# A change to a kernel

A Trainium2 kernel in Tile. Each change is traced through the code before it is run; then its result is given, and at the end why.

## The inputs

From the reference program:

~~~python
D_MODEL = 1024
BATCH = 1
SEQ = 512
DEPTH = 2
GROUP_WIDTH = D_MODEL // 4
MIX_WIDTH = 4 * GROUP_WIDTH
FOX_HEADS = 4
FOX_HEAD_DIM = GROUP_WIDTH // FOX_HEADS
Q_BLOCK = 128
GLA_HEADS = 4
GLA_DV = GROUP_WIDTH // GLA_HEADS
GLA_DK = GLA_DV // 2
GLA_GATE_RANK = 16
GLA_GATE_TAU = 16.0
GLA_CHUNK = 64
MLA_HEADS = 4
MLA_NOPE_DIM = 64
MLA_ROPE_DIM = 32
MLA_V_DIM = GROUP_WIDTH // MLA_HEADS
MLA_Q_LORA = 256
MLA_KV_LORA = 128
ROPE_THETA = 10000.0
SSM_D_INNER = GROUP_WIDTH
SSM_HEAD_DIM = 64
SSM_HEADS = SSM_D_INNER // SSM_HEAD_DIM
SSM_GROUPS = 2
SSM_STATE = 128
SSM_CONV = 4
SSM_CHUNK = 128
SSM_CONV_DIM = SSM_D_INNER + 2 * SSM_GROUPS * SSM_STATE
FFN_HIDDEN = -(-8 * D_MODEL // (3 * 256)) * 256
EPS = 1e-6
IN_COLS = sum(IN_SPLITS)
kernel_name = "hybrid_fox_gla_mla_ssd_block"
~~~

The reference program's inputs, by name, type and shape:

~~~text
x: float32 [1, 512, 1024]
positions: int32 [1, 512]
norm1: float32 [2, 1024]
w_in: float32 [2, 1024, 3000]
fox_f_bias: float32 [2, 4]
gla_gate_w2: float32 [2, 16, 128]
gla_gate_b: float32 [2, 128]
gla_out_norm: float32 [2, 64]
mla_q_norm: float32 [2, 256]
mla_w_uq: float32 [2, 256, 384]
mla_kv_norm: float32 [2, 128]
mla_w_ukv: float32 [2, 128, 512]
ssm_conv_w: float32 [2, 4, 768]
ssm_conv_b: float32 [2, 768]
ssm_dt_bias: float32 [2, 4]
ssm_A_log: float32 [2, 4]
ssm_D: float32 [2, 4]
ssm_norm: float32 [2, 256]
w_out: float32 [2, 1024, 1024]
norm2: float32 [2, 1024]
w_gate: float32 [2, 1024, 2816]
w_up: float32 [2, 1024, 2816]
w_down: float32 [2, 2816, 1024]
final_norm: float32 [1024]
~~~

## The kernel

This version passes the check below. Parts that the changes do not touch are left out, as marked.

~~~python
import numpy as np
import concourse.bass as bass
import concourse.tile as tile
from concourse import mybir
AF = mybir.ActivationFunctionType
ALU = mybir.AluOpType
F32 = mybir.dt.float32
F32R = mybir.dt.float32r
I32 = mybir.dt.int32
PSUM = bass.MemoryType.PSUM
P = 128
T = 512
NB = T // P
D = 1024
KC = D // P
HID = 2816
HC = HID // P
EPS = 1e-6
FQ, FK, FV, FF = 0, 256, 512, 768
GQ, GK, GV, GR, GG = 772, 900, 1028, 1284, 1540
MCQ, MCKV, MKR = 1556, 1812, 1940
SZ, SXBC, SDT = 1972, 2228, 2996
# ... lines 23 to 37 stand in the diff
    c = np.zeros((P, 2), np.float32)
    d = np.arange(P) % 32
    c[:, 0] = _rope_inv()[d % 16]
    c[:, 1] = np.where(d < 16, -1.0, 1.0)
# ... lines 42 to 51 left out
def trunk(tc, I, out, depth=2, dbg=None):
    nc = tc.nc
    PE, V, S, G = nc.tensor, nc.vector, nc.scalar, nc.gpsimd
    def blk(i, n=P):
        return slice(i * n, (i + 1) * n)
    from contextlib import ExitStack
    with ExitStack() as es:
        pool = lambda name, bufs=1, **k: es.enter_context(tc.tile_pool(name=name, bufs=bufs, **k))
        cp = pool("const")
        xp = pool("resid")
        ap = pool("act", bufs=8)
        wp = pool("weights", bufs=3)
        sp = pool("small", bufs=1)
# ... lines 65 to 68 left out
        def ps_proj(name):
            return pj.tile([P, T], F32, tag="pj", name=name)
        def ps_mix(name):
            return pm.tile([P, T], F32, tag="pm", name=name)
        def ps_acc(name):
            return pa.tile([P, T], F32, tag="pa", name=name)
        def tmp(tag, name, cols=T, dt=F32, parts=P):
            return mp.tile([parts, cols], dt, tag=tag, bufs=RINGS[tag], name=name)
# ... lines 77 to 84 left out
        for src, r0 in (("norm1", 0), ("norm2", 16)):
# ... lines 86 to 88 left out
        col = lambda i: pcn[:, i:i + 1] if i < 32 else pcv[:, i - 32:i - 31]
        ones = cp.tile([P, P], F32, name="ones")
        V.memset(ones, 1.0)
        onec = ones[:, 0:1]
        ident = cp.tile([P, P], F32, name="ident")
        G.affine_select(ident, ones, pattern=[[-1, P]], compare_op=ALU.is_equal, fill=0.0, base=0,
                        channel_multiplier=1)
        pps = ps_mix("pps")
        for _ in range(WARM):
# ... lines 98 to 102 left out
        G.affine_select(tri, ones, pattern=[[1, P]], compare_op=ALU.is_ge, fill=0.0, base=0,
                        channel_multiplier=-1)
# ... lines 105 to 107 left out
        G.affine_select(maskT, zeros, pattern=[[1, P]], compare_op=ALU.is_ge, fill=NEG, base=0,
                        channel_multiplier=-1)
        maskA = cp.tile([P, T], F32, name="maskA")
        V.memset(maskA, 0.0)
        G.affine_select(maskA[:, 384:512], zeros, pattern=[[-1, P]], compare_op=ALU.is_ge, fill=-NEG, base=0,
                        channel_multiplier=1)
        ones_h = cp.tile([P, P], F32, name="ones_h")
        V.memset(ones_h, 0.0)
        V.memset(ones_h[0:64, 0:64], 1.0)
        V.memset(ones_h[64:128, 64:128], 1.0)
# ... lines 118 to 126 stand in the diff
                            ident[0:40, 36 + h:37 + h].broadcast_to((40, P)), op=ALU.add)
        def load_vectors():
            prow = tmp("f", "prow", P)
            for r0, src in ((0, I["ssm_conv_w"].rearrange("l t (k p) -> (l t k) p", p=P)),
# ... lines 131 to 144 left out
        for i, nm in enumerate(("fox_f_bias", "ssm_dt_bias", "ssm_A_log", "ssm_D")):
            nc.gpsimd.dma_start(bc[:, :, 4 * i:4 * i + 4], I[nm].unsqueeze(0).broadcast_to((P, 2, 4)))
        rc = cp.tile([P, 2], F32, name="rc")
# ... lines 148 to 181 left out
        class Weights:
            def __init__(self):
                self.queue, self.ready, self.n = [], [], 0
            def add(self, load, nk, ncol, pack=None):
                self.queue.append((load, nk, ncol, pack))
            def fetch(self):
# ... lines 188 to 201 stand in the diff
                        V.tensor_tensor(dst(lo), src(raw), dst(h.bitcast(F32)), op=ALU.subtract)
                    nk, ncol = pack_shape[nk, ncol]
                    n = nk * ncol
                self.ready.append(tuple(t[:, :n].rearrange("p (k c) -> p k c", k=nk) for t in (h, lo)))
            def prefetch(self, n):
                while self.queue and len(self.ready) < n:
                    self.fetch()
            def get(self):
                self.prefetch(AHEAD + 1)
                return self.ready.pop(0)
        W = Weights()
        pack_shape = {(2, 384): (2, 512), (1, 512): (1, 512)}
        def add_block(*srcs):
            nk = sum(s.shape[0] for s in srcs) // P
            def load(v, raw):
                k = 0
                for s in srcs:
                    n = s.shape[0] // P
                    nc.sync.dma_start(v[:, k:k + n, :], s.rearrange("(k p) c -> p k c", p=P))
                    k += n
            W.add(load, nk, srcs[0].shape[1])
# ... lines 223 to 230 left out
        def add_mla(l):
# ... lines 232 to 235 left out
            dst = lambda i: (lambda t: t[:, blk(i, 256)].rearrange("p (h c) -> p h c", h=4))
            src = lambda i: (lambda t: t[:, :512].rearrange("p (h c) -> p h c", h=4)[:, :, blk(i, 64)])
            W.add(lambda v, raw: nc.sync.dma_start(raw[:, :512], I["mla_w_ukv"][l]), 1, 512,
                  [(dst(i), src(i)) for i in range(2)])
        def layer_weights(l):
            win, wout = I["w_in"][l], I["w_out"][l]
            cols = lambda c0: add_block(win[:, c0:c0 + P])
# ... lines 243 to 261 stand in the diff
                for j in range(j0, j1):
                    add_block(I["w_gate"][l][:, blk(j)])
                    add_block(I["w_up"][l][:, blk(j)])
                for m in range(KC):
# ... lines 266 to 276 stand in the diff
            return last
        def prod_tok(ps, parts, b):
            n = len(parts)
            for k, ((ah, al), wh, wl) in enumerate(parts):
                PE.matmul(ps, lhsT=ah[:, blk(b)], rhs=wh, start=k == 0, stop=False)
                PE.matmul(ps, lhsT=ah[:, blk(b)], rhs=wl, start=False, stop=False)
                PE.matmul(ps, lhsT=al[:, blk(b)], rhs=wh, start=False, stop=k == n - 1)
        def rsqrt(ps, n, tag, name, r=None):
            v, t = tmp(tag, f"{name}v"), tmp(tag, f"{name}t")
            r = tmp(tag, f"{name}r") if r is None else r
            V.tensor_scalar(v, ps, 1.0 / n, EPS, op0=ALU.mult, op1=ALU.add)
            S.activation(t, v, AF.Ln)
            S.activation(r, t, AF.Exp, scale=-0.5)
            S.activation(t, r, AF.Square)
# ... lines 291 to 299 stand in the diff
            V.tensor_tensor(t, r, r, op=ALU.mult)
            V.scalar_tensor_tensor(v, t, -0.5, v, op0=ALU.mult, op1=ALU.mult)
            V.scalar_tensor_tensor(r, v, 1.5, r, op0=ALU.add, op1=ALU.mult)
            return r
        class Norm:
            def __init__(self, g0, name):
                self.g0, self.name, self.act = g0, name, []
            def chunk(self, k, src=None):
                name, g = self.name, col(self.g0 + k)
                src = xT[k] if src is None else src
                ah = ap.tile([P, T], F32R, tag="ah", name=f"{name}h{k}")
                al = ap.tile([P, T], F32R, tag="al", name=f"{name}l{k}")
                S.activation(ah, src, AF.Copy, scale=g)
                V.scalar_tensor_tensor(al, src, g, ah.bitcast(F32), op0=ALU.mult, op1=ALU.subtract)
# ... lines 314 to 320 stand in the diff
                    S.activation(sq, xT[k], AF.Square)
                    (V if k == KC - 1 else G).tensor_tensor(self.acc, self.acc, sq, op=ALU.add)
            def columns(self):
                self.ps = ps_mix(f"{self.name}ms")
                for b in range(NB):
                    PE.matmul(self.ps[:, b:b + 1], lhsT=self.acc[:, blk(b)], rhs=onec, start=True, stop=True)
                self.col = rsqrt_col(self.ps[:, 0:4], self.name)
            def spread(self):
                dg = tmp("f", f"{self.name}dg")
                V.tensor_tensor(dg.rearrange("p (b t) -> p b t", b=NB), ident.unsqueeze(1).broadcast_to((P, NB, P)),
                                self.col.unsqueeze(2).broadcast_to((P, NB, P)), op=ALU.mult)
                ps = ps_mix(f"{self.name}sp")
                PE.matmul(ps, lhsT=ones, rhs=dg, start=True, stop=True)
                r = sp.tile([P, T], F32, tag="rn", name=f"{self.name}r")
                S.copy(r, ps)
                return r
            def first_two(self, pa_, pb_, split=KC - 1):
                wa, wb = W.get(), W.get()
                for ks in (range(split), range(split, KC)):
                    for ps, w in ((pa_, wa), (pb_, wb)):
                        last = prod(ps, w, self.act, ks=ks)
                with tc.issue_after(last.ins):
                    self.columns()
                return self.spread()
        def mix_tile(name):
            return tmp("m", f"{name}mix")
        def mix_operand(src, name):
            h = ap.tile([P, T], F32R, tag="ah", name=f"{name}mh")
            lo = ap.tile([P, T], F32R, tag="al", name=f"{name}ml")
            S.copy(h, src)
            V.tensor_tensor(lo, src, h.bitcast(F32), op=ALU.subtract)
            return h, lo
        def joint_gates(l, sm, res):
# ... lines 354 to 359 left out
            y, e, s, s2, p, spl, a, csum, tot = (j(n) for n in ("y", "e", "s", "q", "p", "sp", "a", "cs", "tot"))
# ... lines 361 to 382 left out
            for b in (1, 2):
                V.tensor_tensor(pre[:, b, :], pre[:, b - 1, :], tot[:, b, 0:4], op=ALU.add)
            V.tensor_tensor(csum[:, 1:4, 0:4], csum[:, 1:4, 0:4], pre, op=ALU.add)
            yield
            pr = ps_mix(f"jr{l}")
            for b in range(NB):
                PE.transpose(pr[0:8, blk(b)], csum[:, b, :], ident)
# ... lines 390 to 403 stand in the diff
            S.activation(dec, dec, AF.Exp)
            V.tensor_tensor(dec, dec, spl[:, :, 4:8], op=ALU.mult)
            etot = sp.tile([P, 4, 4], F32, tag="jet", name=f"jet{l}")
            S.activation(etot, tot[:, :, 4:8], AF.Exp)
            lt = lambda nm: tmp("l", f"{nm}{l}")
            xdt, xdc, bt, st = ([lt(f"{nm}{i}") for i in range(2)] for nm in ("xdt", "xdc", "bt", "st"))
# ... lines 410 to 426 left out
            for b in range(3):
# ... lines 428 to 433 left out
                else:
                    for h in range(4):
                        V.scalar_tensor_tensor(sv[b][:, blk(h, 64)], sv[b - 1][:, blk(h, 64)], etot[:, b, h:h + 1],
                                               ps[:, blk(h, 64)], op0=ALU.mult, op1=ALU.add)
            yield
            for g in range(2):
                sc = ps_mix(f"sc{l}_{g}")
# ... lines 441 to 457 stand in the diff
                    for b in range(NB):
                        S.activation(w[:, b, :], w[:, b, :], AF.Exp, bias=ncs[:, b, h:h + 1])
                    V.tensor_tensor(wf, wf, scs, op=ALU.mult)
                    yield
# ... lines 462 to 480 stand in the diff
            w2 = sp.tile([48, P], F32, tag="w2", name=f"w2{l}")
            nc.gpsimd.dma_start(w2[32:48], I["gla_gate_w2"][l])
            pg = ps_mix(f"gg{l}")
            PE.matmul(pg, lhsT=w2[32:48], rhs=sm[32:48, :], start=True, stop=True)
            b2 = col(92 + l)
            mn, e = tmp("g", f"gmn{l}"), tmp("g", f"ge{l}")
            V.tensor_scalar(mn, pg, b2, 0.0, op0=ALU.add, op1=ALU.min)
            S.activation(e, pg, AF.Abs, bias=b2)
            S.activation(e, e, AF.Exp, scale=-1.0)
# ... lines 490 to 497 stand in the diff
            c16 = lambda t: t.rearrange("p (c t) -> p c t", c=16)
            G8, G16 = c8(Gc), c16(Gc)
            dl, ek = tmp("g", f"gdl{l}"), tmp("g", f"gek{l}")
# ... lines 501 to 507 stand in the diff
            G.tensor_tensor(eq, eq, q, op=ALU.mult)
            yield
            pk = ps_mix(f"gk{l}")
            for b in range(NB):
                PE.transpose(pk[:, blk(b)], ek[:, blk(b)], ident)
            kt = tmp("at", f"gkt{l}")
            S.copy(kt, pk)
            d, e32 = tmp("g", f"gd{l}"), tmp("g", f"ge32{l}")
            V.tensor_tensor(c8(d), G8, G8[:, :, 31:32].broadcast_to((P, 8, 64)), op=ALU.subtract)
            S.activation(c8(e32)[:, :, 0:32], c8(d)[:, :, 0:32], AF.Exp, scale=-1.0 / TAU)
            S.activation(c8(e32)[:, :, 32:64], c8(d)[:, :, 32:64], AF.Exp, scale=1.0 / TAU)
            d2, eqd, ekd = tmp("g", f"gd2{l}"), tmp("g", f"geqd{l}"), tmp("g", f"gekd{l}")
            V.tensor_tensor(c16(d2), G16, G16[:, :, 15:16].broadcast_to((P, 16, 32)), op=ALU.subtract)
            S.activation(eqd, d2, AF.Exp, scale=1.0 / TAU)
# ... lines 522 to 528 stand in the diff
                for t, src, ed, half in ((qs, q, eqd, second), (ks, k, ekd, first)):
                    G.memset(t, 0.0)
                    V.tensor_tensor(half(t, 0), half(src, a), half(e32, a), op=ALU.mult)
                    V.tensor_tensor(first(t, 32), first(src, a), first(ed, a), op=ALU.mult)
                    V.tensor_tensor(second(t, 64), second(src, a), second(ed, a), op=ALU.mult)
                return qs, ks
            st = [None]
            for c in range(7):
# ... lines 537 to 542 left out
                if c:
                    V.scalar_tensor_tensor(s, st[-1], eg[:, c:c + 1], ps[:, 0:64], op0=ALU.mult, op1=ALU.add)
                else:
                    V.tensor_copy(s, ps[:, 0:64])
                st.append(s)
                if c % 2:
# ... lines 549 to 555 stand in the diff
                    pt = ps_mix(f"ga{l}_{h}")
                    for c in range(8):
                        hp = 64 * (c % 2)
                        PE.matmul(pt[hp:hp + 64, blk(c // 2, 64)], lhsT=ks[:, blk(c, 64)], rhs=qs[:, blk(c, 64)],
                                  start=True, stop=True)
                    at = tmp("at", f"gat{l}_{h}")
                    G.memset(at, 0.0)
                    at = at.rearrange("p (b i) -> p b i", b=4)
                    for hf in range(2):
                        sl = blk(hf, 64)
                        V.copy_predicated(at[sl, :, sl], gmask[sl].unsqueeze(1).broadcast_to((64, 4, 64)),
                                          pt[sl, 0:256].rearrange("p (c i) -> p c i", c=4))
# ... lines 568 to 592 stand in the diff
                                       accum_out=mx[:, 0:1])
                S.activation(s[:, :n], s[:, :n], AF.Exp, scale=-1.0, bias=mx[:, 0:1], accum_out=mx[:, 1:2])
                V.reciprocal(mx[:, 1:2], mx[:, 1:2])
                V.tensor_scalar(s[:, :n], s[:, :n], mx[:, 1:2], None, op0=ALU.mult)
                return s
            def back(h, qb, s, o):
                n, u = (qb + 1) * P, f"{nm}{l}_{h}_{qb}"
                pt = ps_mix(f"pt{u}")
                for kb in range(qb + 1):
                    PE.transpose(pt[:, blk(kb)], s[:, blk(kb)], ident)
                t = tmp("at", f"at{u}")
# ... lines 604 to 646 stand in the diff
            def start(self, gen, rate=1):
                self.act.append((gen, rate))
            def step(self):
                for item in list(self.act):
                    for _ in range(item[1]):
                        if next(item[0], self) is self:
                            self.act.remove(item)
                            break
            def drain(self, *gens):
                while any(g in [a[0] for a in self.act] for g in gens):
                    self.step()
        R = Runner()
        xT = [xp.tile([P, T], F32, name=f"xT{k}") for k in range(KC)]
# ... lines 660 to 665 left out
        for half in range(2):
# ... lines 667 to 683 left out
        norm.col = rsqrt_col(ssq[:, 0], "n1_0")
        r = norm.spread()
        for l in range(depth):
# ... lines 687 to 690 left out
            rcol = norm.col
            ps = ps_proj(f"sm{l}")
            prod(ps, W.get(), act)
            sm = sp.tile([P, T], F32, tag="sm", name=f"sm{l}")
            V.tensor_tensor(sm, ps, r, op=ALU.mult)
            gates = {}
            R.start(joint_gates(l, sm, gates))
            rg, fr = [], []
            for j in range(10):
# ... lines 700 to 707 left out
                else:
                    c = tmp("f", f"cv{l}_{j}")
                    V.tensor_tensor(c, ps, r, op=ALU.mult)
                    wc = lambda t: col(32 + l * 24 + t * 6 + j - 4)
# ... lines 712 to 718 stand in the diff
            with tc.issue_after(silu.ins):
                S.preload_act_table_set(ACT_SET)
            mix_a = {"s": [], "g": []}
            Gl = []
            def behind(gen):
                for i in range(99):
                    with tc.issue_after(silu.ins):
# ... lines 726 to 732 stand in the diff
            def plain(tag, name, scale=1.0):
                ps = ps_proj(f"{name}{l}")
                prod(ps, W.get(), act)
                t = tmp(tag, f"{name}t{l}")
                V.scalar_tensor_tensor(t, ps, scale, r, op0=ALU.mult, op1=ALU.mult)
                R.step()
                return t
            def tokens(tag):
                v = [tmp(tag, f"{tag}{l}_{i}") for i in range(2)]
                ws = [W.get(), W.get()]
                parts = [(act[k], ws[k // 4][0][:, k % 4, :], ws[k // 4][1][:, k % 4, :]) for k in range(KC)]
                for b in range(NB):
                    ps = ps_proj(f"{tag}p{l}_{b}")[:, 0:256]
                    prod_tok(ps, parts, b)
                    S.activation(v[b // 2][:, blk(b % 2, 256)], ps, AF.Copy, scale=rcol[:, b:b + 1])
# ... lines 748 to 783 stand in the diff
                ps = ps_proj(f"uq{l}_{hd}")
                prod(ps, wq, lat["q"], c0=hd * P)
                t = tmp("b", f"mqh{l}_{hd}")
                V.scalar_tensor_tensor(t, ps, -(96.0 ** -0.5), cs, op0=ALU.mult, op1=ALU.mult)
                mqh.append(t)
                if hd % 2:
                    R.step()
            wk = W.get()
            mkh = [tmp("b", f"mkh{l}_{hd}") for hd in range(4)]
# ... lines 793 to 799 left out
            V.tensor_tensor(x[64:128], sm[64:128], cs[64:128], op=ALU.mult)
            S.copy(x2[64:96], x[96:128])
            with tc.issue_after(last.ins):
                V.tensor_tensor(mkh[0][64:96], x[64:96], x2[64:96], op=ALU.add)
# ... lines 804 to 820 stand in the diff
                    m = 2 * i + c
                    ps = ps_proj(f"oa{l}_{m}")
# ... lines 823 to 829 stand in the diff
                    w = W.get()
                    for c in range(4):
                        m = 4 * i + c
                        ps = (ps_mix if nm == "m" else ps_proj)(f"o{nm}{l}_{m}")
                        prod(ps, w, ops, c0=c * P)
# ... lines 835 to 840 left out
            last_layer = l == depth - 1
            norm = None if last_layer else Norm((l + 1) * 8, f"n1_{l + 1}")
            r = None
            for j0, j1 in HID_PARTS:
                us = []
                for j in range(j0, j1):
# ... lines 847 to 859 left out
                    S.copy(uh, t)
                    V.tensor_tensor(ul, t, uh.bitcast(F32), op=ALU.subtract)
                    us.append((uh, ul))
# ... lines 863 to 904 stand in the diff
def kernel(**inputs):
    import concourse.bacc as bacc
    from concourse.bass_utils import run_bass_kernel_spmd
# ... lines 908 to 910 left out
    I = {}
    for n in _INS + ["rope_const"]:
        a = arrays[f"in_{n}_dram"]
        I[n] = nc.dram_tensor(f"in_{n}_dram", a.shape, mybir.dt.from_np(a.dtype), kind="ExternalInput").ap()
# ... lines 915 to 919 left out
~~~

## The check

Each version is built for the chip and then run in the instruction-level simulator with its race detector on. The run must end, and the outputs must be finite and agree with the reference within bounds. A version can fail by a data race, a semaphore race, a deadlock, NaN or inf, wrong values, a read of memory that it has not written, or a refusal by the build. The simulator fills memory that was never written with NaN and refuses most reads of bytes that still belong to an earlier tile. Tile gives a tile its slot at its first write; tiles of one tag take their slots in the order in which the code first writes them, while other ready work may be reordered; a deadlock over slots is found when the kernel is built.

## Change 1, to the kernel above

~~~diff
--- before.py
+++ after.py
@@ -23,15 +23,14 @@
 NEG = -1.0e30
 TAU = 16.0
 AHEAD = 2
+RAWS, PARTS = 2, 3
 LOOKAHEAD = 2
 RATE_F, RATE_M, RATE_S, RATE_G = 2, 2, 1, 2
 WARM = 12
 FRONT_COLS = (GR, GR + 128, SZ, SZ + 128) + tuple(SXBC + 128 * j for j in range(6))
-RINGS = dict(a=8, b=8, l=8, m=4, gv=2, fv=2, gg=1, gq=1, as_=3, at=2, g=5, f=6)
+RINGS = dict(a=8, b=8, c=8, l=8, rg=2, m=2, gv=2, fv=2, as_=3, at=2, g=3, f=6)
 ACT_SET = "natural_log_exp_and_others"
 HID_PARTS = ((0, 8), (8, 15), (15, 22))
-def on_pool(i):
-    return False
 def _rope_inv():
     return np.float32(10000.0) ** (-(np.arange(16, dtype=np.float32) / np.float32(16.0)))
 def _consts():
@@ -118,9 +117,6 @@
         gmask = cp.tile([P, 64], I32, name="gmask")
         for half in range(2):
             V.tensor_copy(gmask[blk(half, 64)], tri[blk(half, 64), blk(half, 64)])
-        restart = cp.tile([P, 8, 64], F32, name="restart")
-        V.memset(restart, 1.0)
-        V.memset(restart[:, :, 0:1], 0.0)
         sel = cp.tile([40, 4, P], F32R, name="sel")
         for h in range(4):
             V.tensor_tensor(sel[:, h, :], ident[0:40, 4 + h:5 + h].broadcast_to((40, P)),
@@ -188,14 +184,12 @@
                 load, nk, ncol, pack = self.queue.pop(0)
                 i, n = self.n, nk * ncol
                 self.n += 1
-                raw = wp.tile([P, 1024], F32, tag="wr", name=f"wr{i}")
+                raw = wp.tile([P, 1024], F32, tag="wr", bufs=RAWS, name=f"wr{i}")
                 load(raw[:, :n].rearrange("p (k c) -> p k c", k=nk), raw)
-                h = wp.tile([P, 1024], F32R, tag="wh", name=f"wh{i}")
-                lo = wp.tile([P, 1024], F32R, tag="wl", name=f"wl{i}")
+                h, lo = (wp.tile([P, 1024], F32R, tag=f"w{c}", bufs=PARTS, name=f"w{c}{i}") for c in "hl")
                 if pack is None:
                     S.copy(h[:, :n], raw[:, :n])
-                    E = G if on_pool(i) else V
-                    E.tensor_tensor(lo[:, :n], raw[:, :n], h.bitcast(F32)[:, :n], op=ALU.subtract)
+                    V.tensor_tensor(lo[:, :n], raw[:, :n], h.bitcast(F32)[:, :n], op=ALU.subtract)
                 else:
                     for dst, src in pack:
                         S.copy(dst(h), src(raw))
@@ -243,19 +237,17 @@
             for c0 in FRONT_COLS[:2]:
                 cols(c0)
             add_small(l)
-            for c0 in FRONT_COLS[2:] + (GQ, GK):
+            for c0 in FRONT_COLS[2:] + (FK, FQ):
                 cols(c0)
             tok = lambda c0: (add_block(win[0:512, c0:c0 + 256]), add_block(win[512:1024, c0:c0 + 256]))
+            tok(FV)
+            for c0 in (FK + P, FQ + P, MCKV, MCQ, MCQ + P, GQ, GK):
+                cols(c0)
             tok(GV)
-            for c0 in (MCKV, MCQ, MCQ + P, FK, FQ):
-                cols(c0)
-            tok(FV)
-            cols(FK + P)
-            cols(FQ + P)
             add_mla(l)
             for i in range(4):
-                add_block(wout[768:1024, blk(i, 256)], wout[256:512, blk(i, 256)])
-            for r0 in (0, 512):
+                add_block(wout[768:1024, blk(i, 256)], wout[0:256, blk(i, 256)])
+            for r0 in (256, 512):
                 for i in range(2):
                     add_block(wout[r0:r0 + 256, blk(i, 512)])
             for j0, j1 in HID_PARTS:
@@ -266,11 +258,11 @@
                     add_block(I["w_down"][l, j0 * P:j1 * P, blk(m)])
         for l in range(depth):
             layer_weights(l)
-        def prod(ps, w, act, c0=0, ks=None):
+        def prod(ps, w, act, c0=0, ks=None, t=slice(0, T)):
             wh, wl = w
             n = len(act) if ks is None else KC
             for k in range(n) if ks is None else ks:
-                ah, al = act[k]
+                ah, al = (a[:, t] for a in act[k])
                 PE.matmul(ps, lhsT=wh[:, k, c0:c0 + P], rhs=ah, start=k == 0, stop=False)
                 PE.matmul(ps, lhsT=wl[:, k, c0:c0 + P], rhs=ah, start=False, stop=False)
                 last = PE.matmul(ps, lhsT=wh[:, k, c0:c0 + P], rhs=al, start=False, stop=k == n - 1)
@@ -291,9 +283,9 @@
             V.scalar_tensor_tensor(v, t, -0.5, v, op0=ALU.mult, op1=ALU.mult)
             V.scalar_tensor_tensor(r, v, 1.5, r, op0=ALU.add, op1=ALU.mult)
             return r
-        def rsqrt_col(src, name):
-            v, t = (sp.tile([P, 4], F32, tag=f"rc{n}", name=f"{name}{n}") for n in "vt")
-            r = sp.tile([P, 4], F32, tag="rcr", bufs=2, name=f"{name}c")
+        def rsqrt_col(src, name, n=NB):
+            v, t = (sp.tile([P, n], F32, tag=f"rc{i}", name=f"{name}{i}") for i in "vt")
+            r = sp.tile([P, n], F32, tag="rcr", bufs=2, name=f"{name}c")
             V.tensor_scalar(v, src, 1.0 / D, EPS, op0=ALU.mult, op1=ALU.add)
             S.activation(t, v, AF.Ln)
             S.activation(r, t, AF.Exp, scale=-0.5)
@@ -314,7 +306,7 @@
                 self.act.append((ah, al))
             def square(self, k):
                 if k == 0:
-                    self.acc = sp.tile([P, T], F32, tag="nacc", name=f"{self.name}acc")
+                    self.acc = tmp("g", f"{self.name}acc")
                     S.activation(self.acc, xT[k], AF.Square)
                 else:
                     sq = tmp("f", f"{self.name}q{k}")
@@ -390,14 +382,14 @@
             rows = sm[0:8]
             S.copy(rows, pr[0:8, :])
             rr = sp.tile([40, T], F32R, tag="jrr", name=f"jrr{l}")
-            V.memset(rr.bitcast(F32), 0.0)
+            G.memset(rr.bitcast(F32), 0.0)
             V.tensor_copy(rr[0:8], rows)
             V.tensor_tensor(rr[32:40], rows, rr.bitcast(F32)[0:8], op=ALU.subtract)
             ncs = sp.tile([P, 4, 4], F32, tag="jn", name=f"jn{l}")
             V.tensor_scalar(ncs, csum[:, :, 4:8], -1.0, None, op0=ALU.mult)
             dec = sp.tile([P, 4, 4], F32, tag="jd", name=f"jd{l}")
             V.tensor_tensor(dec, ncs, tot[:, :, 4:8], op=ALU.add)
-            res.update(rows=rows, rr=rr, spl=spl, ncs=ncs, dec=dec, tot=tot)
+            res.update(rr=rr, spl=spl, ncs=ncs, dec=dec, tot=tot)
         def ssm(l, fr, g_, res):
             rr, spl, ncs, dec, tot = (g_[n] for n in ("rr", "spl", "ncs", "dec", "tot"))
             z, xs, Bm, Cm = fr[0:2], fr[2:4], fr[4:6], fr[6:8]
@@ -441,17 +433,16 @@
                 for b in range(NB):
                     PE.matmul(sc[:, blk(b)], lhsT=Bm[g][:, blk(b)], rhs=Cm[g][:, blk(b)], start=True, stop=True)
                 y = ps_acc(f"y{l}_{g}")
-                V.memset(y, 0.0)
-                scs = tmp("as_", f"scs{l}_{g}")
+                scs = tmp("g", f"scs{l}_{g}")
                 S.copy(scs, sc)
                 for hh in range(2):
                     h = 2 * g + hh
                     pb = ps_mix(f"pb{l}_{h}")
                     PE.matmul(pb, lhsT=sel[:, h, :], rhs=rr, start=True, stop=True)
-                    ce = tmp("as_", f"ce{l}_{h}", 384)
+                    ce = tmp("g", f"ce{l}_{h}", 384)
                     S.activation(ce, pb[:, P:T], AF.Exp)
                     G.tensor_tensor(ce, ce, Cm[g][:, P:T], op=ALU.mult)
-                    wf = tmp("as_", f"sw{l}_{h}")
+                    wf = tmp("g", f"sw{l}_{h}")
                     w = wf.rearrange("p (b l) -> p b l", b=4)
                     V.tensor_tensor(w, pb.rearrange("p (b l) -> p b l", b=4),
                                     maskT.unsqueeze(1).broadcast_to((P, 4, P)), op=ALU.add)
@@ -462,19 +453,19 @@
                     ys = y[blk(hh, 64), :]
                     for b in range(NB):
                         PE.matmul(ys[:, blk(b)], lhsT=xdt[b // 2][:, blk(4 * (b % 2) + h, 64)], rhs=w[:, b, :],
-                                  start=False, stop=False, skip_group_check=True)
+                                  start=True, stop=not b)
                         if b:
                             PE.matmul(ys[:, blk(b)], lhsT=sv[b - 1][:, blk(h, 64)], rhs=ce[:, blk(b - 1)],
-                                      start=False, stop=True, skip_group_check=True)
+                                      start=False, stop=True)
                 t = mix_tile(f"ssm{l}_{g}")
                 V.scalar_tensor_tensor(t, xs[g], dcol[:, l, g:g + 1], y, op0=ALU.mult, op1=ALU.add)
                 G.tensor_tensor(t, t, z[g], op=ALU.mult)
-                q = tmp("as_", f"sq{l}_{g}")
+                q = tmp("g", f"sq{l}_{g}")
                 S.activation(q, t, AF.Square)
                 yield
                 pn = ps_mix(f"sn{l}_{g}")
                 PE.matmul(pn, lhsT=ones, rhs=q, start=True, stop=True)
-                rn = rsqrt(pn, P, "as_", f"sn{l}_{g}")
+                rn = rsqrt(pn, P, "g", f"sn{l}_{g}")
                 V.scalar_tensor_tensor(t, t, col(100 + 2 * l + g), rn, op0=ALU.mult, op1=ALU.mult)
                 res.append(t)
         def gla_gate(l, sm, res):
@@ -490,8 +481,11 @@
             S.activation(e, e, AF.Ln, bias=onec)
             G.tensor_tensor(mn, mn, e, op=ALU.subtract)
             yield
-            Gc = tmp("gg", f"gG{l}")
-            V.tensor_tensor_scan(Gc, restart.rearrange("p c t -> p (c t)"), mn, 0.0, op0=ALU.mult, op1=ALU.add)
+            restart = tmp("g", f"gre{l}")
+            G.memset(restart, 1.0)
+            G.memset(restart.rearrange("p (c t) -> p c t", c=8)[:, :, 0:1], 0.0)
+            Gc = tmp("c", f"gG{l}")
+            V.tensor_tensor_scan(Gc, restart, mn, 0.0, op0=ALU.mult, op1=ALU.add)
             res.append(Gc)
         def gla(l, q, k, v, rg, Gc, res):
             c8 = lambda t: t.rearrange("p (c t) -> p c t", c=8)
@@ -501,7 +495,7 @@
             V.tensor_tensor(c8(dl), G8, G8[:, :, 63:64].broadcast_to((P, 8, 64)), op=ALU.subtract)
             S.activation(ek, dl, AF.Exp, scale=-1.0 / TAU)
             G.tensor_tensor(ek, ek, k, op=ALU.mult)
-            eq = tmp("gq", f"gq{l}")
+            eq = tmp("c", f"gq{l}")
             S.activation(eq, Gc, AF.Exp, scale=1.0 / TAU)
             eg = sp.tile([P, 8], F32, tag="geg", name=f"geg{l}")
             V.tensor_copy(eg.unsqueeze(2), c8(eq)[:, :, 63:64])
@@ -522,7 +516,7 @@
             S.activation(ekd, d2, AF.Exp, scale=-1.0 / TAU)
             yield
             def roles(h):
-                qs, ks = (tmp("b", f"{nm}{l}_{h}", parts=96) for nm in ("gqs", "gks"))
+                qs, ks = (tmp("a", f"{nm}{l}_{h}", parts=96) for nm in ("gqs", "gks"))
                 a = 32 * h
                 first = lambda t, a: c8(t[a:a + 32])[:, :, 0:32]
                 second = lambda t, a: c8(t[a:a + 32])[:, :, 32:64]
@@ -549,7 +543,6 @@
                     yield
             for pr in range(2):
                 o = ps_acc(f"go{l}_{pr}")
-                V.memset(o, 0.0)
                 for hh in range(2):
                     h = 2 * pr + hh
                     qs, ks = roles(h)
@@ -568,25 +561,26 @@
                     yield
                     for b in range(NB):
                         PE.matmul(o[blk(hh, 64), blk(b)], lhsT=v[b // 2][:, blk(4 * (b % 2) + h, 64)], rhs=at[:, b, :],
-                                  start=False, stop=False, skip_group_check=True)
-                    for c in range(1, 8):
-                        PE.matmul(o[blk(hh, 64), blk(c, 64)], lhsT=st[c][blk(h, 32), :], rhs=eq[blk(h, 32), blk(c, 64)],
-                                  start=False, stop=True, skip_group_check=True)
-                sq = tmp("g", f"gsq{l}_{pr}")
+                                  start=True, stop=False, skip_group_check=True)
+                        for c in (2 * b, 2 * b + 1):
+                            if c:
+                                PE.matmul(o[blk(hh, 64), blk(c, 64)], lhsT=st[c][blk(h, 32), :],
+                                          rhs=eq[blk(h, 32), blk(c, 64)], start=False, stop=True, skip_group_check=True)
+                sq = tmp("c", f"gsq{l}_{pr}")
                 S.activation(sq, o, AF.Square)
                 yield
                 pn = ps_mix(f"gn{l}_{pr}")
                 PE.matmul(pn, lhsT=ones_h, rhs=sq, start=True, stop=True)
-                rn = rsqrt(pn, 64, "g", f"gn{l}_{pr}")
-                t = mix_tile(f"gla{l}_{pr}")
-                V.scalar_tensor_tensor(t, o, col(112 + l), rn, op0=ALU.mult, op1=ALU.mult)
-                G.tensor_tensor(t, t, rg[pr], op=ALU.mult)
-                res.append(t)
-        def attention(l, nm, kd, qh, kh, v, res):
+                rn = rsqrt(pn, 64, "c", f"gn{l}_{pr}")
+                V.scalar_tensor_tensor(sq, o, col(112 + l), rn, op0=ALU.mult, op1=ALU.mult)
+                G.tensor_tensor(rg[pr], sq, rg[pr], op=ALU.mult)
+                res.append(rg[pr])
+        def attention(l, nm, terms, v, res):
             def front(h, qb):
                 n, u = (qb + 1) * P, f"{nm}{l}_{h}_{qb}"
                 ps = ps_mix(f"s{u}")
-                PE.matmul(ps[:, :n], lhsT=qh[h][:kd, blk(qb)], rhs=kh[h][:kd, :n], start=True, stop=True)
+                for i, (q, k, d) in enumerate(terms[h]):
+                    PE.matmul(ps[:, :n], lhsT=q[:d, blk(qb)], rhs=k[:d, :n], start=i == 0, stop=i == len(terms[h]) - 1)
                 s = tmp("as_", f"as{u}")
                 mx = sp.tile([P, 2], F32, tag="amx", bufs=8, name=f"mx{u}")
                 V.tensor_tensor_reduce(s[:, :n], ps[:, :n], maskA[:, T - n:], 1.0, 3.0e38, ALU.add, ALU.min,
@@ -604,43 +598,86 @@
                 S.copy(t[:, :n], pt[:, :n])
                 for kb in range(qb + 1):
                     PE.matmul(o[blk(h % 2, 64), blk(qb)], lhsT=v[kb // 2][:, blk(4 * (kb % 2) + h, 64)],
-                              rhs=t[:, blk(kb)], start=False, stop=kb == qb, skip_group_check=True)
+                              rhs=t[:, blk(kb)], start=kb == 0, stop=kb == qb)
             blocks = [(h, qb) for h in range(4) for qb in range(NB)]
             o, held = None, []
             for i in range(len(blocks) + LOOKAHEAD):
                 if i < len(blocks):
+                    while len(terms) <= blocks[i][0]:
+                        yield
                     held.append(front(*blocks[i]))
                 if i >= LOOKAHEAD:
                     h, qb = blocks[i - LOOKAHEAD]
                     if (h % 2, qb) == (0, 0):
                         o = ps_acc(f"{nm}o{l}_{h // 2}")
-                        V.memset(o, 0.0)
                     back(h, qb, held.pop(0), o)
                     if (h % 2, qb) == (1, NB - 1):
                         res.append(mix_operand(o, f"{nm}{l}_{h // 2}"))
                 yield
-        def latents(l, cq, ckv, res):
-            for nm, chunks, g0 in (("k", [ckv], 98 + l), ("q", cq, 94 + 2 * l)):
-                sqs = []
-                for i, c in enumerate(chunks):
-                    sq = tmp("f", f"msq{nm}{l}_{i}")
-                    S.activation(sq, c, AF.Square)
-                    sqs.append(sq)
-                if len(sqs) == 2:
-                    G.tensor_tensor(sqs[0], sqs[0], sqs[1], op=ALU.add)
-                ps = ps_mix(f"mn{nm}{l}")
-                PE.matmul(ps, lhsT=ones, rhs=sqs[0], start=True, stop=True)
-                rn = rsqrt(ps, P * len(chunks), "f", f"mr{nm}{l}")
-                parts = []
-                for i, c in enumerate(chunks):
-                    V.scalar_tensor_tensor(c, c, col(g0 + i), rn, op0=ALU.mult, op1=ALU.mult)
-                    h = tmp("l", f"m{nm}h{l}_{i}", dt=F32R)
-                    lo = tmp("l", f"m{nm}l{l}_{i}", dt=F32R)
-                    S.copy(h, c)
-                    V.tensor_tensor(lo, c, h.bitcast(F32), op=ALU.subtract)
-                    parts.append((h, lo))
-                res[nm] = parts
-                yield
+        def latents(l, nm, chunks, g0, res):
+            sqs = []
+            for i, c in enumerate(chunks):
+                sq = tmp("f", f"msq{nm}{l}_{i}")
+                S.activation(sq, c, AF.Square)
+                sqs.append(sq)
+            if len(sqs) == 2:
+                G.tensor_tensor(sqs[0], sqs[0], sqs[1], op=ALU.add)
+            yield
+            ps = ps_mix(f"mn{nm}{l}")
+            PE.matmul(ps, lhsT=ones, rhs=sqs[0], start=True, stop=True)
+            rn = rsqrt(ps, P * len(chunks), "f", f"mr{nm}{l}")
+            yield
+            for i, c in enumerate(chunks):
+                V.scalar_tensor_tensor(c, c, col(g0 + i), rn, op0=ALU.mult, op1=ALU.mult)
+                h = tmp("l", f"m{nm}h{l}_{i}", dt=F32R)
+                lo = tmp("l", f"m{nm}l{l}_{i}", dt=F32R)
+                S.copy(h, c)
+                V.tensor_tensor(lo, c, h.bitcast(F32), op=ALU.subtract)
+                res.append((h, lo))
+        def last_part(us):
+            acc, xg, banks = tmp("g", "nfacc"), [], {}
+            def feature(m, ps, t):
+                V.tensor_tensor(xT[m][:, t], xT[m][:, t], ps[:, t], op=ALU.add)
+                V.tensor_scalar(xg[m][:, t], xT[m][:, t], col(104 + m), None, op0=ALU.mult)
+                sq = tmp("f", f"nfq{m}") if m else acc
+                S.activation(sq[:, t], xT[m][:, t], AF.Square)
+                if m:
+                    (G if m < KC - 2 else V).tensor_tensor(acc[:, t], acc[:, t], sq[:, t], op=ALU.add)
+            def turn(b, m, bank=None):
+                if (b, m // 4) not in banks:
+                    banks[b, m // 4] = bank(f"fo{b}_{m // 4}")
+                PE.transpose(banks[b, m // 4][:, blk(m % 4)], xg[m][:, blk(b)], ident)
+            pair = []
+            for m in range(KC):
+                xg.append(ap.tile([P, T], F32, tag="ah", name=f"xg{m}"))
+                ps, w = ps_proj(f"dl_{m}"), W.get()
+                if m >= KC - 2:
+                    pair.append((m, ps, w))
+                    continue
+                prod(ps, w, us)
+                feature(m, ps, slice(0, T))
+                for b in range(2):
+                    turn(b, m, ps_acc if m >= 4 else ps_mix)
+            for half in range(2):
+                t, bs = blk(half, 256), range(2 * half, 2 * half + 2)
+                for m, ps, w in pair:
+                    prod(ps[:, t], w, us, t=t)
+                    feature(m, ps, t)
+                for m in range(KC) if half else (6, 7):
+                    for b in bs:
+                        turn(b, m, ps_proj if m >= 4 else ps_mix)
+                ps = ps_mix(f"fms{half}")
+                for b in bs:
+                    PE.matmul(ps[:, b % 2:b % 2 + 1], lhsT=acc[:, blk(b)], rhs=onec, start=True, stop=True)
+                rc = rsqrt_col(ps[:, 0:2], f"nf{half}", 2)
+                for h in range(2):
+                    for b in bs:
+                        o = tmp("c", f"foo{b}_{h}")
+                        if b % 2:
+                            V.tensor_scalar(o, banks[b, h], rc[:, b % 2:b % 2 + 1], None, op0=ALU.mult)
+                        else:
+                            S.activation(o, banks[b, h], AF.Copy, scale=rc[:, b % 2:b % 2 + 1])
+                        nc.sync.dma_start(out[0, blk(b), blk(h, T)], o)
         class Runner:
             def __init__(self):
                 self.act = []
@@ -712,7 +749,7 @@
                     S.activation(a, c, AF.Identity, scale=wc(3), bias=col(80 + l * 6 + j - 4))
                     for n in (1, 2, 3):
                         V.scalar_tensor_tensor(a[:, n:], c[:, :T - n], wc(3 - n), a[:, n:], op0=ALU.mult, op1=ALU.add)
-                o = tmp("b" if j < 2 else "a", f"fo{l}_{j}")
+                o = tmp("rg" if j < 2 else "a", f"fo{l}_{j}")
                 silu = S.activation(o, a, AF.Silu)
                 (rg if j < 2 else fr).append(o)
                 R.step()
@@ -726,7 +763,6 @@
                         if next(gen, gen) is gen:
                             return
                     yield
-            R.start(behind(gla_gate(l, sm, Gl)))
             g_s = behind(ssm(l, fr, gates, mix_a["s"]))
             R.start(g_s, RATE_S)
             R.step()
@@ -748,36 +784,47 @@
                     if b % 2:
                         R.step()
                 return v
-            gq = plain("b", "gq", 32.0 ** -0.5)
-            gk = plain("b", "gk")
+            rr = gates["rr"]
+            f_terms = []
+            mix_f, mix_m = [], []
+            for c in range(2):
+                hold = {}
+                for nm, scale, one, row in (("k", 1.0, -1.0, 66), ("q", -0.125, 1.0, 64)):
+                    ps = ps_proj(f"f{nm}p{l}_{c}")
+                    prod(ps, W.get(), act)
+                    for hh in range(2):
+                        h, sl = 2 * c + hh, blk(hh, 64)
+                        t = tmp("f", f"f{nm}t{l}_{h}", parts=64)
+                        a, b = (tmp("cb"[c], f"f{nm}{i}{l}_{h}", dt=F32R, parts=n) for i, n in (("a", P), ("b", 68)))
+                        V.scalar_tensor_tensor(t, ps[sl], scale, r[sl], op0=ALU.mult, op1=ALU.mult)
+                        S.copy(a[0:64], t)
+                        lo, again = (b[0:64], a[64:128]) if nm == "k" else (a[64:128], b[0:64])
+                        V.tensor_tensor(lo, t, a.bitcast(F32)[0:64], op=ALU.subtract)
+                        S.copy(again, t)
+                        G.memset(b.bitcast(F32)[64:68], one)
+                        nc.gpsimd.dma_start(b[row:row + 2], rr[h:h + 33:32])
+                        hold[nm, hh] = a, b
+                    R.step()
+                for hh in range(2):
+                    f_terms.append([(hold["q", hh][i], hold["k", hh][i], n) for i, n in ((0, P), (1, 68))])
+                if c == 0:
+                    fv = tokens("fv")
+                    g_f = attention(l, "f", f_terms, fv, mix_f)
+                    R.start(g_f, RATE_F)
+            lat = {"k": [], "q": []}
+            ckv = plain("f", "mckv")
+            g_lat = [latents(l, "k", [ckv], 98 + l, lat["k"])]
+            R.start(g_lat[0])
+            cq = [plain("f", f"mcq{c}") for c in range(2)]
+            g_lat.append(latents(l, "q", cq, 94 + 2 * l, lat["q"]))
+            R.start(g_lat[1])
+            R.start(gla_gate(l, sm, Gl))
+            gq = plain("a", "gq", 32.0 ** -0.5)
+            gk = plain("a", "gk")
             gv = tokens("gv")
             g_g = gla(l, gq, gk, gv, rg, Gl[0], mix_a["g"])
             R.start(g_g, RATE_G)
-            ckv = plain("f", "mckv")
-            cq = [plain("f", f"mcq{c}") for c in range(2)]
-            lat = {}
-            g_lat = latents(l, cq, ckv, lat)
-            R.start(g_lat)
-            rows = gates["rows"]
-            fqh, fkh = [], []
-            mix_f, mix_m = [], []
-            for c in range(2):
-                for dst, nm, scale, one, row in ((fkh, "fkh", 1.0, -1.0, 64), (fqh, "fqh", -0.125, 1.0, 65)):
-                    ps = ps_proj(f"{nm}p{l}_{c}")
-                    prod(ps, W.get(), act)
-                    for hh in range(2):
-                        h, sl = 2 * c + hh, blk(hh, 64)
-                        t = tmp("a", f"{nm}{l}_{h}", parts=66)
-                        ev = V.scalar_tensor_tensor(t[0:64], ps[sl], scale, r[sl], op0=ALU.mult, op1=ALU.mult)
-                        with tc.issue_after(ev.ins):
-                            V.memset(t[64:66], one)
-                        nc.gpsimd.dma_start(t[row:row + 1], rows[h:h + 1])
-                        dst.append(t)
-                    R.step()
-                if c == 0:
-                    fv = tokens("fv")
-                    R.start(attention(l, "f", 66, fqh, fkh, fv, mix_f), RATE_F)
-            R.drain(g_lat)
+            R.drain(*g_lat)
             wq = W.get()
             mqh = []
             for hd in range(4):
@@ -804,17 +851,19 @@
             V.tensor_copy(mkh[0][96:128], mkh[0][64:96])
             for hd in range(1, 4):
                 V.tensor_copy(mkh[hd][64:128], mkh[0][64:128])
+            m_terms = [[(q, k, P)] for q, k in zip(mqh, mkh)]
             mv = [tmp("l", f"mv{l}_{i}") for i in range(2)]
-            for b in range(NB):
-                ps = ps_proj(f"uv{l}_{b}")[:, 0:256]
-                prod_tok(ps, [(lat["k"][0], wk[0][:, 0, 256:512], wk[1][:, 0, 256:512])], b)
-                S.copy(mv[b // 2][:, blk(b % 2, 256)], ps)
+            for i in range(2):
+                ps = ps_proj(f"uv{l}_{i}")
+                for b in range(2):
+                    prod_tok(ps[:, blk(b, 256)], [(lat["k"][0], wk[0][:, 0, 256:512], wk[1][:, 0, 256:512])], 2 * i + b)
+                S.copy(mv[i], ps)
             R.step()
-            g_m = attention(l, "m", P, mqh, mkh, mv, mix_m)
+            g_m = attention(l, "m", m_terms, mv, mix_m)
             R.start(g_m, RATE_M)
-            R.drain(g_s, g_g)
+            R.drain(g_s, g_f)
             norm2 = Norm(16 + l * 8, f"n2_{l}")
-            ops = [mix_operand(t, f"mo{l}_{i}") for i, t in enumerate(mix_a["s"] + mix_a["g"])]
+            ops = [mix_operand(t, f"ms{l}_{i}") for i, t in enumerate(mix_a["s"])] + mix_f
             for i in range(4):
                 w = W.get()
                 for c in range(2):
@@ -823,7 +872,9 @@
                     prod(ps, w, ops, c0=c * P)
                     V.tensor_tensor(xT[m], xT[m], ps, op=ALU.add)
                     R.step()
-            for nm, ops in (("f", mix_f), ("m", mix_m)):
+            R.drain(g_g)
+            mix_g = [mix_operand(t, f"mg{l}_{i}") for i, t in enumerate(mix_a["g"])]
+            for nm, ops in (("g", mix_g), ("m", mix_m)):
                 if nm == "m":
                     R.drain(g_m)
                 for i in range(2):
@@ -863,42 +914,16 @@
                 if j1 == HC:
                     with tc.issue_after(silu.ins):
                         S.preload_act_table_set(ACT_SET)
+                if j1 == HC and last_layer:
+                    last_part(us)
+                    continue
                 for m in range(KC):
                     ps = ps_proj(f"d{l}_{j0}_{m}")
                     prod(ps, W.get(), us)
                     V.tensor_tensor(xT[m], xT[m], ps, op=ALU.add)
-                    if j1 < HC:
-                        continue
-                    if not last_layer:
+                    if j1 == HC:
                         norm.chunk(m)
                         norm.square(m)
-                        continue
-                    if m == 0:
-                        fin = Norm(104, "nf")
-                        outs = [[ps_mix(f"fo{b}_0") for b in range(NB)], [ps_acc(f"fo{b}_1") for b in range(2)]]
-                    xg = ap.tile([P, T], F32, tag="ah", name=f"xg{m}")
-                    V.tensor_scalar(xg, xT[m], col(104 + m), None, op0=ALU.mult)
-                    fin.act.append(xg)
-                    fin.square(m)
-                    for b, ps in enumerate(outs[m // 4]):
-                        PE.transpose(ps[:, blk(m % 4)], xg[:, blk(b)], ident)
-        ps = ps_proj("fms")
-        for b in range(NB):
-            PE.matmul(ps[:, b:b + 1], lhsT=fin.acc[:, blk(b)], rhs=onec, start=True, stop=True)
-        rcol = rsqrt_col(ps[:, 0:4], "nf")
-        for b in (2, 3):
-            ps = ps_proj(f"fo{b}_1")
-            for k in range(4):
-                PE.transpose(ps[:, blk(k)], fin.act[4 + k][:, blk(b)], ident)
-            outs[1].append(ps)
-        for half in range(2):
-            for b in range(NB):
-                o = tmp("g", f"foo{b}_{half}")
-                if b % 2:
-                    V.tensor_scalar(o, outs[half][b], rcol[:, b:b + 1], None, op0=ALU.mult)
-                else:
-                    S.activation(o, outs[half][b], AF.Copy, scale=rcol[:, b:b + 1])
-                nc.sync.dma_start(out[0, blk(b), blk(half, T)], o)
 _INS = ["x", "positions", "norm1", "w_in", "fox_f_bias", "gla_gate_w2", "gla_gate_b", "gla_out_norm",
         "mla_q_norm", "mla_w_uq", "mla_kv_norm", "mla_w_ukv", "ssm_conv_w", "ssm_conv_b", "ssm_dt_bias",
         "ssm_A_log", "ssm_D", "ssm_norm", "w_out", "norm2", "w_gate", "w_up", "w_down", "final_norm"]
~~~

### Trace

1. The hunks in order.
 - Constants: `RAWS, PARTS = 2, 3`. `RINGS` gains `c=8` and `rg=2`, `m` goes 4→2, `g` goes 5→3, and `gg` and `gq` go.
 - The `restart` const goes. Weights use tag "wr" with 2 slots, "wh" and "wl" with 3.
 - Weight order changes. `prod` takes a column slice `t`. `rsqrt_col` takes `n`.
 - The `Norm` accumulator moves to ring "g". The `rr` memset moves to GpSimd.
 - ssm: no memset of `y`, start flags per block, and `scs`, `ce`, `wf`, `q` and the rsqrt tiles move to "g".
 - gla_gate: `restart` is a "g" tile, `Gc` is in "c". gla: `eq` and `sq` in "c", roles in "a", no memset of `o`, result written into `rg`.
 - attention: `terms` lists and start flags. `latents` is split. `last_part` is new.
 - Main body: FoX first with F32R pairs, then latents, then gla; the output-projection order changes.

2. Is the space still there? Each full mix tile is 512 × 4 = 2048 B per partition. The ring sum was 8+8+8+4+2+2+1+1+3+2+5+6 = 50 and is now 8+8+8+8+2+2+2+2+3+2+3+6 = 54, so +8192 B. "wr" loses one 1024 × 4 = 4096 B slot, `restart` 2048 B and "nacc" 2048 B. The net is 0 B.

3. Does the weight order match the consumers? The queue is FK, FQ, tok(FV), FK+P, FQ+P, MCKV, MCQ, MCQ+P, GQ, GK, tok(GV). The body takes k, q, `tokens("fv")`, k, q, `ckv`, two `cq`, `gq`, `gk`, `tokens("gv")`. For the output, rows 768:1024 with 0:256 meet `mix_a["s"]` + `mix_f`, then 256 meets `mix_g` and 512 meets `mix_m`. They agree.

4. Do the ssm flags lose a partial sum? For b=1, `start=True` writes columns 128:256, then the state matmul adds there with `start=False`. The Trainium skill's PSUM page says a first matmul clears bits over the bank and the written quadrants, but not data. Columns 0:128 are already final, and hh=1 sits in the other two quadrants. All 512 columns are written for both halves, so the missing memset exposes nothing.

5. The same question for gla `o`: block b starts, then c = 2b and 2b+1 add inside its 128 columns; c=0 is skipped because there is no earlier state. Attention finishes every kb of one (h, qb) before the next one starts. Both close.

6. FoX operands: k has `b[64:66]` = -1 and `b[66:68]` = `rr[h], rr[h+32]`; q has `b[66:68]` = 1 and `b[64:66]` = rr. For h=3 the slice 3:36:32 gives rows 3 and 35, inside 40. The memset covers 64:68 before the DMA, and rows 0:64 are filled by the copies or the subtract. The 68-row product adds rr_k - rr_q to the negated score. Its products are hi·hi and lo·hi in term 0 and hi·lo in term 1, so the split is complete.

7. `last_part` banks: two mix banks hold `fo0_0` and `fo1_0`, two acc banks hold `fo0_1` and `fo1_1`, and `dl_6` and `dl_7` are held across both halves. In half 1, `fo2_1` and `fo3_1` come after the last reads of the dl tiles in the code. The pool depths stand in omitted lines. The old tail held four mix and two acc banks at once, so the new demand of mix `fo2_0`, `fo3_0`, `fms1` is met as half 0's outputs retire.

8. Ring "g" with three slots, in ssm: `scs`, `ce` and `wf` are live together, exactly three. The next `ce` comes after the hh=0 matmuls that read the old `ce` and `wf`. `rsqrt` takes v, t, r after `q`; r needs a slot while v and t are in use, but `q` has its last reader in the ones-matmul that feeds v. This alone closes.

9. Ring "g" in gla_gate: `mn`, `e` and `restart`. `e` ends at the subtract, and `restart` is the third tile. The scan writes `Gc` in "c". No fourth is needed.

10. Ring "g" in gla: the unchanged lines declare `dl, ek`, then `d, e32 = tmp("g", ...), tmp("g", ...)`, then `d2, eqd, ekd`, all "g". Going by first write:
 - `dl`: slot 0. `ek`: slot 1. `S.activation(ek, dl, ...)` ends `dl`; the transposes into `pk` end `ek`.
 - `d`: slot 2. `e32`: slot 0 (from `dl`). The two Exp activations from `d` end `d`.
 - `d2`: slot 1 (from `ek`) or slot 2. `eqd`: the remaining one, written by `S.activation(eqd, d2, AF.Exp, scale=1.0 / TAU)`.
 - `ekd`: needs a slot at `S.activation(ekd, d2, AF.Exp, scale=-1.0 / TAU)`.

11. Who can release a slot for `ekd`? `e32` is read by `half(e32, a)` inside `roles`, called for h = 0..3 after this point. `eqd` is read there too, as `ed`. `d2` is read by the very activation that first writes `ekd`. So slots 0, 1 and 2 hold `e32`, `d2` and `eqd`, and none has seen its last reader.

12. Could reordering help? Could `roles` run early and release `e32` and `eqd`? `roles(h)` builds `ks` from `ekd` through `first(ed, a)`, and `e32` is also read for `ks`. For `eqd`, the last reader is head 3's `qs`. Head 3's `ks` multiplies by `e32`, so that read could run without `ekd`, but it writes a `ks` tile in the 8-slot ring "a" that heads 0..2 must pass through first, and their `ks` need `ekd` before their matmuls retire them. Four heads need eight "a" tiles, yet gq and gk, themselves in "a", are read until head 3.

13. That correction leaves ring "a" as the only opening: with `gq` and `gk` in two of eight slots, at most six role tiles fit, heads 0 to 2. Head 3's pair needs head 0's `qs` and `ks` retired by the `pt` matmuls, whose `ks` includes the `ekd` product. So neither the last `eqd` read nor the last `e32` read can happen before `ekd` exists. The cycle holds on every order. With `g=5` the same sequence had room for `e32`, `d2`, `eqd`, `ekd` and one more.

14. Weighing: the arithmetic hunks (PSUM flags, FoX rows, weight order) close, and the SBUF total is unchanged. The one fault found is in ring "g": four tiles must coexist at the first write of `ekd` against three slots, independent of how ssm interleaves. It is a slot cycle that the build would be expected to report as a deadlock before any run.

Verdict before the run: it deadlocks (chance of passing: 4 in 100).

### Result

The version deadlocked.

~~~text
DeadlockException: Deadlock detected!
Tile gqs0_3_2256 (needed by I-2258, InstMemset from kernel.py::524) is waiting for a slot of tag 'a' of pool 'mix' (bufs=8); all of that tag's slots are held by gks0_0_2083, gks0_1_2144, gks0_2_2223, gkt0_1694, gqs0_0_2082, gqs0_1_2143, gqs0_2_2222, gqt0_1609.
Tile gekd0_1987 (needed by I-1990, InstActivation from kernel.py::516) is waiting for a slot of tag 'g' of pool 'mix' (bufs=3); all of that tag's slots are held by gd20_1985, ge320_1981, geqd0_1986.
Tile gat0_2_2241 (needed by I-2242, InstMemset from kernel.py::555) is waiting for a slot of tag 'at' of pool 'mix' (bufs=2); all of that tag's slots are held by gat0_0_2101, gat0_1_2162.
Tile wh33_2736 (needed by I-2738, InstTensorCopy from kernel.py::191) is waiting for a slot of tag 'wh' of pool 'weights' (bufs=3); all of that tag's slots are held by wh30_2465, wh31_2568, wh32_2674.
Tile wr35_2837 (needed by I-2838, InstDMACopy from kernel.py::214) is waiting for a slot of tag 'wr' of pool 'weights' (bufs=2); all of that tag's slots are held by wr33_2734, wr34_2772.
If the tiles on a line above must be live at the same time, raise bufs= for their tag or give some of them another tag.
  line 941, in kernel: with tile.TileContext(nc) as tc:
~~~

## Trying a fix

Steps 10 and 11 found this: `gekd0_1987` waits on tag 'g' (bufs=3), held by `gd20_1985`, `ge320_1981` and `geqd0_1986`. `ekd` can reuse `d2`, whose last reader is the activation writing `ekd`; that adds no SBUF and keeps `g=3`. The other messages wait behind it.

~~~diff
--- before.py
+++ after.py
@@ -511,5 +511,6 @@
             S.activation(c8(e32)[:, :, 0:32], c8(d)[:, :, 0:32], AF.Exp, scale=-1.0 / TAU)
             S.activation(c8(e32)[:, :, 32:64], c8(d)[:, :, 32:64], AF.Exp, scale=1.0 / TAU)
-            d2, eqd, ekd = tmp("g", f"gd2{l}"), tmp("g", f"geqd{l}"), tmp("g", f"gekd{l}")
+            d2, eqd = tmp("g", f"gd2{l}"), tmp("g", f"geqd{l}")
+            ekd = d2
             V.tensor_tensor(c16(d2), G16, G16[:, :, 15:16].broadcast_to((P, 16, 32)), op=ALU.subtract)
             S.activation(eqd, d2, AF.Exp, scale=1.0 / TAU)
~~~

`eqd` reads `d2` before the in-place activation turns it into `ekd`, and both run on the scalar engine in order. Ring "g" then holds `e32`, `eqd` and `ekd`, exactly three, until head 3. Head 0's matmuls can retire its "a" tiles, which frees the other waits. The risk is a fault that the deadlock hid: bank counts in `last_part`, omitted lines, or the numerics of the F32R pairs. No space is added. Chance of passing: 82 in 100.

The patched version passed the check.

The patch cures the fault for the check; the patched version was not run on a chip. It keeps `g=3` and all that the change set out to do. It gives up only a separate buffer for `ekd`: its write must follow the read of `d2` for `eqd`, and both activations are on the scalar engine anyway. By the same count, writing `ekd` first and `eqd` in place should serve too, but that was not run. The run tested no hunk alone.

## Why change 1 failed

The rule comes from the check's description: a tile gets its slot at its first write, and the tiles of one tag share its `bufs` slots. A source read by the instruction that first writes another tile still holds its slot at that moment. Before the change `g=5` protected these lines: the four tiles that must coexist there fitted with one slot over.

On a chip. The build stops while the instructions are being ordered, so no program exists and nothing reaches a chip.

The trace in hindsight. The verdict before the run was right. Steps 10 to 13 decided it, and they hold. Step 7 rests on pool depths that are left out; the patched version keeps `last_part`, so the check accepts those depths. The same pass covers the flags, FoX rows and weight order of steps 3 to 6, though none of them was tested alone. Steps 8 and 9 counted ssm and gla_gate separately in ring "g" and never traced them interleaved. The patched version keeps both in that ring with `g=3`, and it passes; how far the two overlap rests on left-out lines.

To carry over. When a ring's `bufs` is cut, list at each first write the tiles of that tag that still have a later access, read or write, including the source of the instruction doing the write. Then check whether the later accesses can run early or are held by another ring.
